# A change to a kernel

A Trainium2 kernel in Tile. Each change is traced through the code before it is run; then its result is given, and at the end why.

## The inputs

From the reference program:

~~~python
D_MODEL = 2048
BATCH = 1
SEQ = 256
DEPTH = 1
N_ATT_HEADS = 8
HEAD_DIM = 128
ATT_WIDTH = N_ATT_HEADS * HEAD_DIM
MOBA_BLOCK = 256
MOBA_TOPK = 3
Q_CHUNK = 128
N_SGU_GROUPS = 8
SGU_GROUP_DIM = 128
SGU_WIDTH = N_SGU_GROUPS * SGU_GROUP_DIM
SGU_CHUNK = 128
IN_SPLITS = (ATT_WIDTH, ATT_WIDTH, ATT_WIDTH, ATT_WIDTH,
             SGU_WIDTH, SGU_WIDTH, SGU_WIDTH,
             D_MODEL, D_MODEL)
IN_WIDTH = 4 * ATT_WIDTH + 3 * SGU_WIDTH + 2 * D_MODEL
EPS = 1e-6
NEG_INF = -1e30
kernel_name = "hybrid_moba_gmlp_gated_layer"
_drawn_inputs = setup_inputs
def setup_inputs(seed: int = 0) -> dict:
    key = jax.random.key(seed)
    ks = jax.random.split(key, 12)
    f32 = jnp.float32
    x = jax.random.normal(ks[0], (BATCH, SEQ, D_MODEL), f32)
    norm_g = 1.0 + 0.02 * jax.random.normal(ks[1], (DEPTH, D_MODEL), f32)
    w_in = jax.random.normal(ks[2], (DEPTH, D_MODEL, IN_WIDTH), f32) * D_MODEL ** -0.5
    q_norm_g = 1.0 + 0.02 * jax.random.normal(ks[3], (DEPTH, HEAD_DIM), f32)
    k_norm_g = 1.0 + 0.02 * jax.random.normal(ks[4], (DEPTH, HEAD_DIM), f32)
    sgu_norm_g = 1.0 + 0.02 * jax.random.normal(ks[5], (DEPTH, SGU_GROUP_DIM), f32)
    w_spatial = jax.random.normal(ks[6], (DEPTH, N_SGU_GROUPS, SGU_CHUNK, SGU_CHUNK), f32) * SGU_CHUNK ** -0.5
    b_spatial = 1.0 + 0.1 * jax.random.normal(ks[7], (DEPTH, N_SGU_GROUPS, SGU_CHUNK), f32)
    w_proj_a = jax.random.normal(ks[8], (DEPTH, ATT_WIDTH, D_MODEL), f32) * ATT_WIDTH ** -0.5
    w_proj_b = jax.random.normal(ks[9], (DEPTH, SGU_WIDTH, D_MODEL), f32) * SGU_WIDTH ** -0.5
    w_out = jax.random.normal(ks[10], (DEPTH, D_MODEL, D_MODEL), f32) * D_MODEL ** -0.5
    return {"x": x, "norm_g": norm_g, "w_in": w_in, "q_norm_g": q_norm_g,
            "k_norm_g": k_norm_g, "sgu_norm_g": sgu_norm_g, "w_spatial": w_spatial,
            "b_spatial": b_spatial, "w_proj_a": w_proj_a, "w_proj_b": w_proj_b,
            "w_out": w_out}
def setup_inputs(seed=0):
    import zlib
    import numpy as np
    out = dict(_drawn_inputs(seed))
    spreads = {}
    factors = {'norm_g': 6.342, 'q_norm_g': 8.0, 'k_norm_g': 8.0, 'sgu_norm_g': 8.0, 'b_spatial': 2.845}
    for name, (base, spread) in spreads.items():
        noise = np.random.default_rng([zlib.crc32(name.encode()), seed]).standard_normal(out[name].shape)
        drawn = base * np.exp(spread * noise) if base else spread * noise
        out[name] = __import__('jax').numpy.asarray(drawn.astype(out[name].dtype))
    for name, factor in factors.items():
        out[name] = (out[name] * factor).astype(out[name].dtype)
    return out
~~~

## The kernel

This version passes the check below.

~~~python
import inspect
from contextlib import ExitStack
import numpy as np
import concourse.bacc as bacc
import concourse.bass as bass
import concourse.tile as tile
from concourse import mybir
from concourse.bass_utils import run_bass_kernel_spmd
from concourse.masks import make_identity
from concourse._compat import with_exitstack
F32 = mybir.dt.float32
F32R = mybir.dt.float32r
BF16 = mybir.dt.bfloat16
U8 = mybir.dt.uint8
AF = mybir.ActivationFunctionType
ALU = mybir.AluOpType
AX = mybir.AxisListType
P = 128
S = 256
D = 2048
KT = D // P
H = 8
EPS = 1e-6
NEG_INF = -1e30
ATT_SCALE = P ** -0.5
WORDS = 2048
B = 512
COLS = {"q": 0, "k": 1024, "v": 2048, "za": 3072, "ub": 4096, "vb": 5120, "zb": 6144,
        "ga": 7168, "gb": 9216}
SK = (0, 1, 2, 3)
MIXED = (4, 5, 0, 1, 6, 2, 3, 7)
LATE = (5, 6, 0, 1, 2, 3, 4, 7)
GATE = (5, 0, 1, 6, 2, 3, 4, 7)
OUT = ((0, 1, 2, 4, 3, 5, 6, 7), (4, 0, 1, 5, 2, 3, 6, 7))
PLAIN = (0, 1, 2, 3, 4, 5, 6, 7)
GATE6 = (6, 0, 1, 2, 3, 4, 5, 7)
ORDER = {"vb": (4, 5, 6, 0, 1, 2, 3, 7)}
FIVE = ("g",)
SIX = ()
SCRATCH = ("vb", "ub", "zb", "g", "out")
NVEC = KT + 2 + H
def sevens(name, c):
    return SK + (4, 5)[:2 if name == "g" and c in SIX else name in FIVE]
def schedule():
    s = []
    def quad(name, c, order):
        s.extend(("quad", name, c, kp, n) for n, kp in enumerate(order))
    quad("q", 0, PLAIN)
    for name in ("k", "v", "za", "vb", "ub", "zb"):
        quad(name, 0, ORDER.get(name, MIXED))
    for c in range(4):
        quad("g", c, GATE6 if c in SIX else GATE)
        s.extend(("proj", "proj", c, q, q) for q in range(4))
    for c in range(2):
        quad("out", c, OUT[c])
    return s
@with_exitstack
def hybrid_layer_kernel(
    ctx: ExitStack,
    tc: tile.TileContext,
    w: bass.AP,
    xT: bass.AP,
    x: bass.AP,
    wsT: bass.AP,
    sg: bass.AP,
    out: bass.AP,
):
    nc = tc.nc
    G = schedule()
    NG = len(G)
    const = ctx.enter_context(tc.tile_pool(name="const", bufs=1))
    big = ctx.enter_context(tc.tile_pool(name="big", bufs=10))
    unit = ctx.enter_context(tc.tile_pool(name="unit", bufs=10))
    wpool = ctx.enter_context(tc.tile_pool(name="wpool", bufs=6))
    small = ctx.enter_context(tc.tile_pool(name="small", bufs=4))
    psum = ctx.enter_context(tc.tile_pool(name="psum", bufs=1, space=bass.MemoryType.PSUM))
    dram = ctx.enter_context(tc.tile_pool(name="dram", bufs=1, space=bass.MemoryType.DRAM))
    def slot(dtype, name):
        return big.tile([P, WORDS], dtype, tag="big", name=name)
    def u(name, dtype=F32):
        return unit.tile([P, B], dtype, tag="u", name=name)
    def bank(b, name):
        return psum.tile([P, B], F32, tag=f"b{b}", name=name)
    def f(ap):
        return ap.bitcast(F32)
    engines = (mybir.EngineType.SP, mybir.EngineType.Pool, mybir.EngineType.Activation, mybir.EngineType.DVE,
               mybir.EngineType.PE)
    ctx.enter_context(tc.manual_schedule(engines=set(engines)))
    raw, wh, wl, th, tl = {}, {}, {}, {}, {}
    pre = {}
    ring = [dram.tile([P, B], F32, tag=f"ring{n}", name=f"ring{n}") for n in range(10)]
    def strassen(i):
        if i >= NG or G[i][0] != "quad" or G[i][1] == G[0][1]:
            return False
        return G[i][3] in sevens(*G[i][1:3])
    def load_piece(i, a, b):
        nc.sync.dma_start(raw[i][:, a:b], w[i, :, a:b])
    def new_raw(i):
        raw[i] = wpool.tile([P, WORDS], F32, tag="raw", bufs=4, name=f"raw{i}")
    def pre_copy(i):
        if i < NG and strassen(i) and G[i][1] in SCRATCH:
            pre[i] = ring[len(pre) % len(ring)]
            nc.sync.dma_start(pre[i], w[i, :, 0:B])
    def pre_sum(i):
        if i in pre:
            nc.gpsimd.dma_start(pre[i], w[i, :, B:2 * B], accum_op=ALU.add)
    def load(i, pieces=1):
        if i >= NG:
            return
        new_raw(i)
        if i in pre:
            nc.sync.dma_start(raw[i][:, 0:B], pre[i])
            load_piece(i, B, WORDS)
            return
        n = WORDS // pieces
        for a in range(pieces):
            load_piece(i, a * n, (a + 1) * n)
    def halve(h, l, r):
        nc.scalar.copy(h, r)
        nc.vector.tensor_tensor(l, r, f(h), op=ALU.subtract)
    def split(i, pieces=1, js=None, mid=(), late=()):
        def run(hook):
            for fn, a in hook:
                fn(*a)
        if i >= NG:
            run(mid)
            run(late)
            return
        r = raw[i]
        if not strassen(i):
            if i not in wh:
                wh[i] = wpool.tile([P, WORDS], F32R, tag="wh", bufs=3, name=f"wh{i}")
                wl[i] = wpool.tile([P, WORDS], F32R, tag="wl", bufs=3, name=f"wl{i}")
            n = WORDS // pieces
            for j in js or range(pieces):
                sl = slice(j * n, (j + 1) * n)
                halve(wh[i][:, sl], wl[i][:, sl], r[:, sl])
            run(mid)
            run(late)
            return
        t = wpool.tile([P, 3 * B], F32, tag="t", bufs=1, name=f"t{i}")
        wh[i] = wpool.tile([P, WORDS], F32R, tag="wh", bufs=3, name=f"wh{i}")
        wl[i] = wpool.tile([P, WORDS], F32R, tag="wl", bufs=3, name=f"wl{i}")
        th[i] = wpool.tile([P, 3 * B], F32R, tag="th", bufs=3, name=f"th{i}")
        tl[i] = wpool.tile([P, 3 * B], F32R, tag="tl", bufs=2, name=f"tl{i}")
        T1, T2, T3 = (t[:, a * B:(a + 1) * B] for a in range(3))
        if i in pre:
            nc.scalar.copy(wh[i], r)
            run(mid)
        else:
            nc.scalar.copy(wh[i][:, B:], r[:, B:])
            run(mid)
            nc.vector.tensor_tensor(r[:, 0:B], r[:, 0:B], r[:, B:2 * B], op=ALU.add)
            nc.scalar.copy(wh[i][:, 0:B], r[:, 0:B])
        nc.vector.tensor_tensor(T2, r[:, 0:B], r[:, 2 * B:3 * B], op=ALU.add)
        nc.vector.tensor_tensor(T1, T2, r[:, B:2 * B], op=ALU.subtract)
        nc.vector.tensor_tensor(T3, T2, r[:, 3 * B:], op=ALU.add)
        nc.scalar.copy(th[i], t)
        run(late)
        nc.vector.tensor_tensor(wl[i], r, f(wh[i]), op=ALU.subtract)
        nc.vector.tensor_tensor(tl[i], t, f(th[i]), op=ALU.subtract)
    X = {}
    def heads(ap):
        return ap.rearrange("p (h d) -> p h d", d=P)
    xv = u("xv")
    vec0 = xv[:, 0:NVEC]
    vec = const.tile([P, NVEC], F32, name="vec")
    xt = [slot(F32, f"xt{i}").rearrange("p (k t) -> p k t", t=S) for i in range(2)]
    xh, xl = [], []
    def load_x(p0, p1):
        nc.sync.dma_start(xt[p0 // 8][:, p0 % 8:(p1 - 1) % 8 + 1, :],
                          xT[:, NVEC + p0 * S:NVEC + p1 * S].rearrange("p (k t) -> p k t", t=S))
    new_raw(0)
    nc.sync.dma_start(xv[:, 0:NVEC + S], xT[:, 0:NVEC + S])
    load_piece(0, 0, B)
    load_piece(0, B, 2 * B)
    load_x(1, 2)
    load_piece(0, 2 * B, WORDS)
    load_x(2, 4)
    load(1, pieces=2)
    load_x(4, 8)
    load(2, pieces=2)
    load_x(8, 10)
    load(3, pieces=2)
    load_x(10, 12)
    load_x(12, 16)
    xn = [slot(F32, f"xnat{m}") for m in range(2)]
    def load_nat():
        for m in range(2):
            nc.sync.dma_start(xn[m], x[m * P:(m + 1) * P, :])
    for i in range(2):
        xh.append(slot(F32R, f"xuh{i}").rearrange("p (k t) -> p k t", t=S))
        xl.append(slot(F32R, f"xul{i}").rearrange("p (k t) -> p k t", t=S))
    warm = unit.tile([P, B], BF16, tag="u", name="warm")
    nc.vector.memset(warm, 0.0)
    ps_w = bank(0, "ps_w")
    for _ in range(8):
        nc.tensor.matmul(ps_w, warm[:, 0:P], warm, start=True, stop=True)
    def split_x(kp, js=None):
        i, a = kp // 4, 2 * (kp % 4)
        for j in js or range(2):
            src = xv[:, NVEC:NVEC + S] if kp + j == 0 else xt[i][:, a + j, :]
            nc.scalar.activation(xt[i][:, a + j, :], src, AF.Copy, scale=vec0[:, 2 * kp + j:2 * kp + j + 1])
        sl = slice(a + js[0], a + js[0] + 1) if js else slice(a, a + 2)
        src = xt[i][:, sl, :]
        nc.scalar.copy(xh[i][:, sl, :], src)
        nc.vector.tensor_tensor(xl[i][:, sl, :], src, f(xh[i][:, sl, :]), op=ALU.subtract)
    ident = const.tile([P, P], F32, name="ident")
    make_identity(nc, ident)
    mhalf = const.tile([P, 8], F32, name="mhalf")
    nc.gpsimd.memset(mhalf[:, 0:4], -0.5)
    ninf = mhalf[:, 4:5]
    nc.gpsimd.memset(ninf, NEG_INF)
    tri_f = u("tri_f").rearrange("p (h t) -> p h t", t=P)
    nc.gpsimd.memset(tri_f, 1.0)
    nc.gpsimd.affine_select(out=tri_f, in_=tri_f, pattern=[[0, 4], [1, P]], base=0,
                            channel_multiplier=-1, compare_op=ALU.is_gt, fill=0.0)
    tri = const.tile([P, 4, P], U8, name="tri")
    nc.gpsimd.tensor_copy(tri, tri_f)
    gain = const.tile([P, P], F32, name="gain")
    def load_mix():
        X["ws"] = [u(f"ws{c}") for c in range(2)]
        for c in range(2):
            t = heads(X["ws"][c])
            nc.sync.dma_start(t, wsT[:, 4 * c:4 * c + 4, :])
        nc.sync.dma_start(gain, bass.AP(tensor=sg.tensor, offset=sg.offset, ap=[[0, P], [1, P]]))
    def causal_mix():
        for c in range(2):
            t = heads(X["ws"][c])
            nc.gpsimd.affine_select(out=t, in_=t, pattern=[[0, 4], [1, P]], base=0,
                                    channel_multiplier=-1, compare_op=ALU.is_ge, fill=0.0)
    rstd = const.tile([P, 2], F32, name="rstd")
    ssum = const.tile([P, 2], F32, name="ssum")
    def rsqrt(dst, src, n, count):
        ms = small.tile([P, 8], F32, tag="ms", name="ms")
        nc.vector.tensor_scalar(ms[:, :n], src, 1.0 / count, EPS, op0=ALU.mult, op1=ALU.add)
        nc.gpsimd.tensor_tensor(dst, ms[:, :n], mhalf[:, :n], op=ALU.pow)
    def stats():
        for m in range(2):
            nc.scalar.activation(xn[m], xn[m], AF.Square, accum_out=ssum[:, m:m + 1])
        rsqrt(rstd, ssum, 2, D)
    def spare(t):
        return t.rearrange("p (k h) t -> p k h t", h=2)[:, :, 0, P:]
    def forms_4():
        Fs = u("F4").rearrange("p (a k t) -> p a k t", a=4, t=P)
        four_forms(Fs, xt[1][:, 0:2, :])
        X["F4"] = Fs[:, :, 0]
    F5h, F5l = (const.tile([P, B], F32R, name=n).rearrange("p (a k t) -> p a k t", a=4, t=P) for n in ("F5h", "F5l"))
    def forms_5():
        Fs = u("F5").rearrange("p (a k t) -> p a k t", a=4, t=P)
        four_forms(Fs, xt[1][:, 2:4, :])
        nc.scalar.copy(F5h, Fs)
        nc.vector.tensor_tensor(F5l, Fs, f(F5h), op=ALU.subtract)
    def halves_4():
        nc.scalar.copy(spare(xh[0]), X["F4"])
        nc.vector.tensor_tensor(spare(xl[0]), X["F4"], f(spare(xh[0])), op=ALU.subtract)
    def forms(src, name):
        src = xt[0] if src == "x" else X[src, 0]
        Fs = slot(F32, f"F{name}").rearrange("p (a k t) -> p a k t", a=4, t=P)
        four_forms(Fs, src)
        X["F", name] = Fs
    def four_forms(Fs, src):
        X4 = src.rearrange("p (k h) t -> p k h t", h=2)
        a11, a12, a21, a22 = X4[:, :, 0, 0:P], X4[:, :, 1, 0:P], X4[:, :, 0, P:], X4[:, :, 1, P:]
        F = [Fs[:, a] for a in range(4)]
        nc.vector.tensor_tensor(F[0], a22, a21, op=ALU.subtract)
        nc.vector.scalar_tensor_tensor(F[1], F[0], -1.0, a11, op0=ALU.mult, op1=ALU.subtract)
        nc.vector.tensor_tensor(F[2], a11, a21, op=ALU.subtract)
        nc.vector.tensor_tensor(F[3], a12, F[1], op=ALU.add)
    def halves_h(name):
        Fh = X["Fh", name] = slot(F32R, f"Fh{name}").rearrange("p (a k t) -> p a k t", a=4, t=P)
        nc.scalar.copy(Fh, X["F", name])
    def halves_l(name):
        Fl = X["Fl", name] = slot(F32R, f"Fl{name}").rearrange("p (a k t) -> p a k t", a=4, t=P)
        nc.vector.tensor_tensor(Fl, X["F", name], f(X["Fh", name]), op=ALU.subtract)
    def three(acc, hi, lo, bh, bl, start, stop, first=False):
        order = ((lo, bh), (hi, bh), (hi, bl))
        if first:
            order = ((hi, bh), (lo, bh), (hi, bl))
        for n, (a, b) in enumerate(order):
            nc.tensor.matmul(acc, a, b, start=(start and n == 0), stop=(stop and n == 2))
    BLK = {"12": 0, "11": 1, "22": 2, "21": 3}
    def direct(L, hs, ls, i, kp, start, stop):
        t, a = kp // 4, 2 * (kp % 4)
        order = [(c, kh) for c in range(4) for kh in range(2)]
        if i == 0:
            order = [(c, kh) for kh in range(2) for col in (1, 0) for c in (col, 2 + col)]
        for c, kh in order:
            r, col = c // 2, c % 2
            hi = hs[t][:, a + kh, r * P:(r + 1) * P]
            lo = ls[t][:, a + kh, r * P:(r + 1) * P]
            o = BLK[f"{kh + 1}{col + 1}"] * B
            three(L[c], hi, lo, wh[i][:, o:o + B], wl[i][:, o:o + B], start[c == 3] and kh == 0, stop and kh == 1,
                  first=(i == 0))
    def seven(E, L, i, kp, first, last, started, hs, ls, Fh, Fl):
        a = 2 * (kp % 4)
        def A(kh, r):
            return hs[kp // 4][:, a + kh, r * P:(r + 1) * P], ls[kp // 4][:, a + kh, r * P:(r + 1) * P]
        def Fm(n):
            if G[i][1] != "out" and kp == 4:
                return spare(hs[0])[:, n], spare(ls[0])[:, n]
            if G[i][1] != "out" and kp == 5:
                return F5h[:, n, 0], F5l[:, n, 0]
            return Fh[:, n, kp % 4, :], Fl[:, n, kp % 4, :]
        def W(b):
            o = BLK[b] * B
            return wh[i][:, o:o + B], wl[i][:, o:o + B]
        def T(n):
            if n == 0:
                return W("12")
            return th[i][:, (n - 1) * B:n * B], tl[i][:, (n - 1) * B:n * B]
        for acc, (hi, lo), (bh, bl) in ((L[0], A(1, 0), W("21")), (L[1], Fm(3), W("22")), (E[0], A(0, 0), W("11")),
                                       (E[3], Fm(0), T(0)), (E[2], Fm(2), T(1)), (E[1], Fm(1), T(2)),
                                       (L[2], A(1, 1), T(3))):
            three(acc, hi, lo, bh, bl, first if any(acc is e for e in E) else not started, last and any(acc is e for e in E))
    def early(E, name, res=None):
        c11, h, c22, c12 = (u(f"{name}_{n}") for n in ("c11", "h", "c22", "c12"))
        nc.scalar.copy(c11, E[0])
        nc.vector.tensor_tensor(h, E[1], c11, op=ALU.add)
        nc.vector.tensor_tensor(c12, E[3], h, op=ALU.add)
        nc.vector.tensor_tensor(h, E[2], h, op=ALU.add)
        nc.vector.tensor_tensor(c22, E[3], h, op=ALU.add)
        if res:
            for t, r, op in ((c11, res[0], ALU.add), (c12, res[1], ALU.subtract), (h, res[2], ALU.add),
                             (c22, res[3], ALU.subtract)):
                nc.vector.tensor_tensor(t, t, r, op=op)
        return c11, c12, h, c22
    def final_one(L, e, j, sl=slice(0, B)):
        nc.vector.tensor_tensor(e[j][:, sl], L[j][:, sl], e[j][:, sl], op=ALU.subtract if j % 2 else ALU.add)
    def final(L, e):
        for j in range(4):
            final_one(L, e, j)
        c11, c12, h, c22 = e
        return [[c11, c12], [h, c22]]
    QUARTERS = ((0, 0), (1, 0), (0, 1), (1, 1))
    def squares(name, n):
        m, c = QUARTERS[n]
        C = X[name][m][c]
        ss = X["ss", name, n] = small.tile([P, 4], F32, tag="ss", bufs=8, name="ss")
        junk = u("junk")
        scale = rstd[:, m:m + 1] if name == "k" else 1.0
        for h in range(4):
            nc.scalar.activation(junk[:, h * P:(h + 1) * P], C[:, h * P:(h + 1) * P], AF.Square,
                                 scale=scale, accum_out=ss[:, h:h + 1])
    def root(name, n):
        X["rs", name, n] = small.tile([P, 4], F32, tag="rs", bufs=8, name="rs")
        rsqrt(X["rs", name, n], X["ss", name, n], 4, P)
    def norm(name, n):
        m, c = QUARTERS[n]
        C = X[name][m][c]
        rs = X["rs", name, n]
        if name == "k":
            nc.scalar.activation(rs, rs, AF.Copy, scale=rstd[:, m:m + 1])
        for h in range(4):
            sl = C[:, h * P:(h + 1) * P]
            nc.scalar.activation(sl, sl, AF.Copy, scale=rs[:, h:h + 1])
        if name == "vb":
            t = heads(C)
            nc.vector.tensor_tensor(t, t, gain[:, None, :].to_broadcast([P, 4, P]), op=ALU.mult)
    def func(name, fn):
        for m in range(2):
            for c in range(2):
                nc.scalar.activation(X[name][m][c], X[name][m][c], fn, scale=rstd[:, m:m + 1])
    def transpose4(b, src, name):
        ps = bank(b, name)
        for h in range(4):
            nc.tensor.transpose(ps[:, h * P:(h + 1) * P], src[:, h * P:(h + 1) * P], ident)
        return ps.rearrange("p (h t) -> p h t", t=P)
    def turn_qk(name, banks):
        dst = X[name + "T"] = slot(F32, name + "T").rearrange("p (h t) -> p h t", t=S)
        col = KT + (0 if name == "q" else 1)
        ps = [transpose4(banks[n], X[name][m][c], f"ps_{name}T{m}{c}") for n, (m, c) in enumerate(QUARTERS)]
        yield
        for (m, c), ps in zip(QUARTERS, ps):
            nc.scalar.activation(dst[:, 4 * c:4 * c + 4, m * P:(m + 1) * P], ps, AF.Copy, scale=vec[:, col:col + 1])
    def score(banks):
        X["S1"] = slot(F32, "S1").rearrange("p (h t) -> p h t", t=S)
        for hg in range(2):
            X["S0", hg] = u(f"S0{hg}").rearrange("p (h t) -> p h t", t=P)
        qT, kT = X["qT"], X["kT"]
        n = 0
        for hg in range(2):
            for c, b in ((0, 0), (1, 0), (1, 1)):
                ps = bank(banks[n % 4], f"ps_s{c}{hg}{b}")
                n += 1
                for h in range(4):
                    nc.tensor.matmul(ps[:, h * P:(h + 1) * P], qT[:, 4 * hg + h, c * P:(c + 1) * P],
                                     kT[:, 4 * hg + h, b * P:(b + 1) * P], start=True, stop=True)
                pv = ps.rearrange("p (h t) -> p h t", t=P)
                dst = X["S0", hg] if c == 0 else X["S1"][:, 4 * hg:4 * hg + 4, b * P:(b + 1) * P]
                nc.scalar.copy(dst, pv)
                if b == c:
                    nc.vector.copy_predicated(dst, tri, ninf[:, None, :].to_broadcast([P, 4, P]))
    def scores(hg, c):
        return X["S0", hg] if c == 0 else X["S1"][:, 4 * hg:4 * hg + 4, :]
    def soft_max(hg):
        for c in range(2):
            mx = small.tile([P, 4], F32, tag="mx", name="mx")
            nc.vector.reduce_max(mx, scores(hg, c), axis=AX.X)
            nm = X["nm", c, hg] = small.tile([P, 4], F32, tag="nm", name="nm")
            nc.vector.tensor_scalar_mul(nm, mx, -ATT_SCALE)
    def soft_exp(hg):
        for c in range(2):
            s = scores(hg, c)
            sm = X["sm", c, hg] = small.tile([P, 4], F32, tag="sm", name="sm")
            for h in range(4):
                nc.scalar.activation(s[:, h, :], s[:, h, :], AF.Exp, bias=X["nm", c, hg][:, h:h + 1],
                                     scale=ATT_SCALE, accum_out=sm[:, h:h + 1])
    def soft_sum(hg):
        for c in range(2):
            rc = X["rc", c, hg] = small.tile([P, 4], F32, tag="rc", bufs=4, name="rc")
            nc.vector.reciprocal(rc, X["sm", c, hg])
    def turn_p(hg, banks):
        pt = X["PT", hg] = slot(F32, f"PT{hg}")[:, 0:12 * P].rearrange("p (n h t) -> p n h t", n=3, t=P)
        PS = []
        for n, (c, b) in enumerate(((0, 0), (1, 0), (1, 1))):
            s = scores(hg, c)
            PS.append(bank(banks[n], f"ps_p{hg}{n}"))
            for h in range(4):
                nc.tensor.transpose(PS[n][:, h * P:(h + 1) * P], s[:, h, b * P:(b + 1) * P], ident)
        yield
        for n, (c, b) in enumerate(((0, 0), (1, 0), (1, 1))):
            ps = PS[n]
            nc.scalar.activation(pt[:, n], ps.rearrange("p (h t) -> p h t", t=P), AF.Copy, scale=rstd[:, b:b + 1])
    def attend(hg, banks):
        v, pt = X["v"], X["PT", hg]
        for c in range(2):
            ps = bank(banks[c], f"ps_a{hg}{c}")
            for h in range(4):
                sl = slice(h * P, (h + 1) * P)
                nc.tensor.matmul(ps[:, sl], pt[:, c, h, :], v[0][hg][:, sl], start=True, stop=(c == 0))
                if c == 1:
                    nc.tensor.matmul(ps[:, sl], pt[:, 2, h, :], v[1][hg][:, sl], start=False, stop=True)
            za = X["za"][c][hg]
            for h in range(4):
                sl = slice(h * P, (h + 1) * P)
                nc.scalar.activation(za[:, sl], za[:, sl], AF.Copy, scale=X["rc", c, hg][:, h:h + 1])
            with tc.high_priority():
                nc.vector.tensor_tensor(za, ps, za, op=ALU.mult)
    def mix(banks):
        PS = []
        for n, (m, c) in enumerate(QUARTERS):
            ps = bank(banks[n], f"ps_m{c}{m}")
            for j in range(4):
                sl = slice(j * P, (j + 1) * P)
                nc.tensor.matmul(ps[:, sl], X["ws"][c][:, sl], X["vb"][m][c][:, sl], start=True, stop=True)
            PS.append(ps)
        yield
        for c in range(2):
            for m in range(2):
                vn, ps = X["vb"][m][c], PS[2 * c + m]
                for j in range(4):
                    sl = slice(j * P, (j + 1) * P)
                    g = KT + 2 + 4 * c + j
                    nc.scalar.activation(vn[:, sl], ps[:, sl], AF.Identity, bias=vec[:, g:g + 1])
    def spatial():
        for m in range(2):
            for c in range(2):
                nc.vector.tensor_tensor(X["ub"][m][c], X["ub"][m][c], X["vb"][m][c], op=ALU.mult)
    def gate_b():
        for m in range(2):
            for c in range(2):
                nc.vector.tensor_tensor(X["zb"][m][c], X["zb"][m][c], X["ub"][m][c], op=ALU.mult)
    def halves(dst_h, dst_l, ps):
        nc.scalar.copy(dst_h, ps)
        nc.vector.tensor_tensor(dst_l, ps, f(dst_h), op=ALU.subtract)
    def turn_z(name, banks):
        X[name + "h"] = slot(F32R, name + "h").rearrange("p (k t) -> p k t", t=S)
        X[name + "l"] = slot(F32R, name + "l").rearrange("p (k t) -> p k t", t=S)
        ps = [transpose4(banks[n], X[name][m][c], f"ps_{name}{m}{c}") for n, (m, c) in enumerate(QUARTERS)]
        yield
        for (m, c), ps in zip(QUARTERS, ps):
            d = (slice(None), slice(4 * c, 4 * c + 4), slice(m * P, (m + 1) * P))
            halves(X[name + "h"][d], X[name + "l"][d], ps)
    def turn_m(c, ms, banks):
        i = c % 2
        for a in ("mh", "ml") + (("mf",) if i == 0 else ()):
            if (a, i) not in X:
                X[a, i] = slot(F32 if a == "mf" else F32R, f"{a}{i}").rearrange("p (k t) -> p k t", t=S)
        PS = [transpose4(b, X["m", c][m], f"ps_mT{c}{m}") for m, b in zip(ms, banks)]
        yield
        for m, ps in zip(ms, PS):
            d = (slice(None), slice(c // 2, 8, 2), slice(m * P, (m + 1) * P))
            if i == 0:
                nc.scalar.copy(X["mf", i][d], ps)
            if c == 0 and m == 1:
                continue
            halves(X["mh", i][d], X["ml", i][d], ps)
    def merge(c, Y):
        g = X["g", c]
        for m in range(2):
            nc.vector.tensor_tensor(g[m][0], Y[m], g[m][0], op=ALU.mult)
        for m in range(2):
            nc.vector.tensor_tensor(g[m][1], Y[2 + m], g[m][1], op=ALU.mult)
            nc.vector.tensor_tensor(g[m][0], g[m][0], g[m][1], op=ALU.add)
        X["m", c] = [g[0][0], g[1][0]]
    def mm_rows(acc, hl, i, kts, k0, first, last, by_row=False):
        order = [(kk, m) for kk in range(4) for m in range(2)]
        if by_row:
            order = [(kk, m) for m in range(2) for kk in range(4)]
        for kk, m in order:
            hi, lo = hl(k0 + kk, m)
            three(acc[m], hi, lo, wh[i][:, kk * B:(kk + 1) * B], wl[i][:, kk * B:(kk + 1) * B],
                  first and kk == 0, last and kk == 3)
    xres = {}
    def load_res(c):
        xres[c] = [u(f"xres{c}{j}") for j in range(4)]
        for j, t in enumerate(xres[c]):
            m, o = j // 2, (2 * c + j % 2) * B
            nc.scalar.dma_start(t, x[m * P:(m + 1) * P, o:o + B])
    def post_out(c, L, e):
        for j in range(4):
            m, o = j // 2, (2 * c + j % 2) * B
            pieces = 2 if (c, j) == (1, 3) else 1
            n = B // pieces
            for a in range(pieces):
                sl = slice(a * n, (a + 1) * n)
                final_one(L, e, j, sl)
                nc.sync.dma_start(out[m * P:(m + 1) * P, o + a * n:o + (a + 1) * n], e[j][:, sl])
    first = {}
    for i, g in enumerate(G):
        first.setdefault((g[1], g[2]), i)
    later = {}
    def at(i, fn, *a, when="post"):
        later.setdefault((i, when), []).append((fn, a))
    free = {}
    def aux(fn, *a, n0=0, n1=4):
        fn(*a, free["banks"][n0:n1])
    i0 = first["q", 0]
    at(i0 + 3, load_nat)
    at(i0 + 4, lambda: nc.scalar.copy(vec, vec0))
    at(i0 + 4, forms_4)
    at(i0 + 4, forms_5)
    at(i0 + 5, forms, "x", "x")
    at(i0 + 5, stats)
    at(i0 + 6, halves_h, "x")
    at(i0 + 6, halves_l, "x")
    at(i0 + 8, halves_4)
    def normalise(name, i):
        for n in range(4):
            at(i + n, squares, name, n)
            at(i + 1 + n, root, name, n)
            at(i + 2 + n, norm, name, n)
    i0 = first["k", 0]
    normalise("q", i0 + 1)
    i0 = first["v", 0]
    at(i0 + 0, turn_qk, "q", None)
    normalise("k", i0 + 1)
    i0 = first["za", 0]
    at(i0 + 0, turn_qk, "k", None)
    at(i0 + 1, score, None)
    for hg in range(2):
        at(i0 + 2 + hg, soft_max, hg)
        at(i0 + 3 + hg, soft_exp, hg, when="mid")
        at(i0 + 4 + hg, soft_sum, hg)
    i0 = first["vb", 0]
    at(i0 + 0, turn_p, 0, None)
    at(i0 + 0, func, "za", AF.Silu, when="mid")
    at(i0 + 1, turn_p, 1, None)
    at(i0 + 1, attend, 0, None)
    at(i0 + 2, attend, 1, None)
    at(i0 + 3, load_mix)
    i0 = first["ub", 0]
    at(i0 + 0, turn_z, "za", None)
    at(i0 + 0, causal_mix)
    at(i0 + 1, func, "vb", AF.Gelu_apprx_tanh, when="mid")
    normalise("vb", i0 + 2)
    i0 = first["zb", 0]
    at(i0 + 0, mix, None)
    at(i0 + 1, func, "ub", AF.Gelu_apprx_tanh, when="mid")
    at(i0 + 2, spatial)
    i0 = first["g", 0]
    at(i0 + 1, func, "zb", AF.Silu, when="mid")
    at(i0 + 5, gate_b)
    at(first["proj", 0] + 0, turn_z, "zb", "late")
    i0 = first["proj", 3]
    at(i0 - 1, turn_m, 0, (0, 1), "E23")
    at(i0 + 0, turn_m, 2, (0, 1), "L01")
    at(i0 + 1, forms, "mf", "m")
    at(i0 + 2, halves_h, "m", when="mid")
    at(i0 + 2, halves_l, "m")
    at(i0 + 2, turn_m, 1, (0, 1), "L23")
    i0 = first["out", 0]
    at(i0 + 0, turn_m, 3, (0,), "L3")
    at(i0 + 1, turn_m, 3, (1,), "L3")
    at(i0 + 2, load_res, 0)
    at(first["out", 1] - 1, load_res, 1)
    split_x(0, [0])
    split(0, 4, [0])
    split(0, 4, [1])
    split_x(0, [1])
    split(0, 4, [2])
    split(0, 4, [3])
    for kp in range(1, 4):
        split_x(kp)
        if kp < 2:
            split(kp, 4)
    def fac(name):
        if name == "out":
            return [X.get(("mh", i)) for i in range(2)], [X.get(("ml", i)) for i in range(2)]
        return xh, xl
    def direct22(i):
        return any(not strassen(j) for j in range(i - G[i][4], i))
    SOON = {first["proj", 3] + 3}
    E, L = [0, 2, 4, 3], [1, 5, 6, 7]
    e = None
    def take(i, when):
        return later.pop((i, when), [])
    def run(todo, i):
        for fn, a in todo:
            a = list(a)
            if a and fn in (turn_qk, score, turn_p, attend, turn_z, mix, turn_m):
                if a[-1] is None:
                    a[-1] = list(E)
                    if fn is turn_p and a[0] == 1:
                        a[-1] = [E[3], E[0], E[1]]
                    if fn is attend:
                        a[-1] = E[2 * a[0]:]
                elif a[-1] == "late":
                    a[-1] = E[2:4] + L[0:2]
                elif a[-1] == "E23":
                    a[-1] = E[2:4]
                elif a[-1] == "L01":
                    a[-1] = L[0:2]
                elif a[-1] == "L23":
                    a[-1] = L[2:4]
                elif a[-1] == "L3":
                    a[-1] = L[3:4]
            rest = fn(*a)
            if inspect.isgenerator(rest):
                next(rest)
                if fn in (turn_qk, turn_z, turn_m):
                    at(i + 1, next, rest, None, when="mid")
                else:
                    next(rest, None)
    for i, (kind, name, c, kp, n) in enumerate(G):
        if i:
            load(i + 3)
        pre_copy(i + 11)
        pre_sum(i + 8)
        plain = i < 8
        done = []
        if kind == "quad":
            if n == 0:
                if i and G[i - 1][0] == "quad":
                    E, L = L, E
                Lt = [bank(b, f"acc_{name}{c}_{j}") for j, b in enumerate(L[:3])]
                Et, begun = None, False
            if len(Lt) == 3 and (plain or not strassen(i)):
                Lt.append(bank(L[3], f"acc_{name}{c}_3"))
            if strassen(i) and Et is None:
                Et = [bank(b, f"seven_{name}{c}_{j}") for j, b in enumerate(E)]
            if strassen(i):
                left = [j for j in range(i + 1, i + 8 - n) if strassen(j)]
                f8 = "m" if name == "out" else "x"
                seven(Et, Lt, i, kp, not begun, not left, n > 0, *fac(name), X["Fh", f8], X["Fl", f8])
                begun = True
                if not left:
                    done.append(("early", Et, f"{name}{c}", xres.get(c) if name == "out" else None))
            else:
                direct(Lt, *fac(name), i, kp, (n == 0, not direct22(i)), n == 7)
            if n == 7:
                done.append(("quad", Lt))
        elif kind == "proj":
            if n % 2 == 0:
                Y = (Y if n else []) + [bank(E[n + m], f"y{n}_{c}{m}") for m in range(2)]
            z = ("za", "zb")[n // 2]
            def hl(k, m):
                return (X[z + "h"][:, k, m * P:(m + 1) * P], X[z + "l"][:, k, m * P:(m + 1) * P])
            mm_rows(Y[n // 2 * 2:], hl, i, None, 4 * (n % 2), n % 2 == 0, n % 2 == 1)
            if n == 3:
                done.append(("proj", Y))
        def evacuate(i=i, name=name, c=c, plain=plain, done=done):
            nonlocal e
            for what, *a in done:
                if what == "early":
                    e = early(*a)
                elif what == "proj":
                    merge(c, *a)
                elif plain:
                    X[name] = [[u(f"{name}{m}{j}") for j in range(2)] for m in range(2)]
                    for j in range(4):
                        nc.scalar.activation(X[name][j // 2][j % 2], a[0][j], AF.Copy, scale=rstd[:, j // 2:j // 2 + 1])
                elif name == "out":
                    post_out(c, a[0], e)
                elif name == "g":
                    X["g", c] = final(a[0], e)
                    at(i + 1, func, ("g", c), AF.Sigmoid, when="mid")
                else:
                    X[name] = final(a[0], e)
        run(take(i, "pre"), i)
        soon = i in SOON
        split(i + 2, 2 if i < 2 else 1, mid=take(i, "mid"), late=[(evacuate, ())] if soon else ())
        if i < 4:
            split_x(i + 4)
        if not soon:
            evacuate()
        run(take(i, "post"), i)
def weight_stream(w_in, w_proj_a, w_proj_b, w_out):
    g = []
    wi = w_in.reshape(KT, P, -1)
    wo = w_out.reshape(KT, P, -1)
    pa = w_proj_a.reshape(8, P, -1)
    pb = w_proj_b.reshape(8, P, -1)
    for kind, name, c, kp, n in schedule():
        if kind == "quad":
            if name == "g":
                c0 = [COLS["ga"] + c * B, COLS["gb"] + c * B]
            elif name == "out":
                c0 = [2 * c * B, (2 * c + 1) * B]
            else:
                c0 = [COLS[name], COLS[name] + B]
            src = wo if name == "out" else wi
            blk = {f"{a + 1}{b + 1}": src[kp + 8 * a, :, c0[b]:c0[b] + B] for a in range(2) for b in range(2)}
            g.append(np.concatenate([blk["12"], blk["11"], blk["22"], blk["21"]], axis=1))
        else:
            q = n % 2
            g.append((pa, pb)[n // 2][4 * q:4 * q + 4, :, c * B:(c + 1) * B].transpose(1, 0, 2).reshape(P, WORDS))
    return np.ascontiguousarray(np.stack(g))
def kernel(x, norm_g, w_in, q_norm_g, k_norm_g, sgu_norm_g, w_spatial, b_spatial,
           w_proj_a, w_proj_b, w_out):
    x = np.asarray(x)
    xs = x[0]
    pair = [kp + 8 * h for kp in range(8) for h in range(2)]
    ins = {
        "w": weight_stream(*(np.asarray(a)[0] for a in (w_in, w_proj_a, w_proj_b, w_out))),
        "xT": np.ascontiguousarray(np.concatenate(
            [np.asarray(norm_g)[0].reshape(KT, P)[pair].T, np.asarray(q_norm_g)[0][:, None],
             np.asarray(k_norm_g)[0][:, None], np.asarray(b_spatial)[0].T,
             xs.reshape(S, KT, P)[:, pair].transpose(2, 1, 0).reshape(P, KT * S)], axis=1)),
        "x": np.ascontiguousarray(xs),
        "wsT": np.ascontiguousarray(np.asarray(w_spatial)[0].transpose(2, 0, 1)),
        "sg": np.ascontiguousarray(np.asarray(sgu_norm_g)[0]),
    }
    nc = bacc.Bacc("TRN2", target_bir_lowering=False, num_devices=1, dynamic_dma_scratch_size=1024)
    args = [nc.dram_tensor(f"in_{n}", a.shape, mybir.dt.from_np(a.dtype), kind="ExternalInput").ap()
            for n, a in ins.items()]
    args.append(nc.dram_tensor("out_0", (S, D), F32, kind="ExternalOutput").ap())
    with tile.TileContext(nc) as tc:
        hybrid_layer_kernel(tc, *args)
    r = run_bass_kernel_spmd(nc, [{f"in_{n}": a for n, a in ins.items()}], core_ids=[0])
    return r.results[0]["out_0"].reshape(x.shape)
~~~

## The check

Each version is built for the chip and then run in the instruction-level simulator with its race detector on. The run must end, and the outputs must be finite and agree with the reference within bounds. A version can fail by a data race, a semaphore race, a deadlock, NaN or inf, wrong values, a read of memory that it has not written, or a refusal by the build. The simulator fills memory that was never written with NaN and refuses most reads of bytes that still belong to an earlier tile. Tile gives a tile its slot at its first write; tiles of one tag take their slots in the order in which the code first writes them, while other ready work may be reordered; a deadlock over slots is found when the kernel is built.

## Change 1, to the kernel above

~~~diff
--- before.py
+++ after.py
@@ -31,7 +31,7 @@
 MIXED = (4, 5, 0, 1, 6, 2, 3, 7)
 LATE = (5, 6, 0, 1, 2, 3, 4, 7)
 GATE = (5, 0, 1, 6, 2, 3, 4, 7)
-OUT = ((0, 1, 2, 4, 3, 5, 6, 7), (4, 0, 1, 5, 2, 3, 6, 7))
+OUT = ((3, 0, 1, 5, 2, 4, 6, 7), (4, 0, 1, 5, 2, 3, 6, 7))
 PLAIN = (0, 1, 2, 3, 4, 5, 6, 7)
 GATE6 = (6, 0, 1, 2, 3, 4, 5, 7)
 ORDER = {"vb": (4, 5, 6, 0, 1, 2, 3, 7)}
@@ -40,6 +40,8 @@
 SCRATCH = ("vb", "ub", "zb", "g", "out")
 NVEC = KT + 2 + H
 def sevens(name, c):
+    if name == "out":
+        return ((0, 1, 2, 4), SK)[c]
     return SK + (4, 5)[:2 if name == "g" and c in SIX else name in FIVE]
 def schedule():
     s = []
@@ -280,28 +282,30 @@
         for n, (a, b) in enumerate(order):
             nc.tensor.matmul(acc, a, b, start=(start and n == 0), stop=(stop and n == 2))
     BLK = {"12": 0, "11": 1, "22": 2, "21": 3}
-    def direct(L, hs, ls, i, kp, start, stop):
+    def direct(L, hs, ls, i, kp, start, stop, hook=None):
         t, a = kp // 4, 2 * (kp % 4)
         order = [(c, kh) for c in range(4) for kh in range(2)]
         if i == 0:
             order = [(c, kh) for kh in range(2) for col in (1, 0) for c in (col, 2 + col)]
-        for c, kh in order:
+        for j, (c, kh) in enumerate(order):
+            if hook and j == 6:
+                hook()
             r, col = c // 2, c % 2
             hi = hs[t][:, a + kh, r * P:(r + 1) * P]
             lo = ls[t][:, a + kh, r * P:(r + 1) * P]
             o = BLK[f"{kh + 1}{col + 1}"] * B
             three(L[c], hi, lo, wh[i][:, o:o + B], wl[i][:, o:o + B], start[c == 3] and kh == 0, stop and kh == 1,
                   first=(i == 0))
-    def seven(E, L, i, kp, first, last, started, hs, ls, Fh, Fl):
+    def seven(E, L, i, kp, first, last, started, hs, ls, Fh, Fl, hook=None):
         a = 2 * (kp % 4)
         def A(kh, r):
             return hs[kp // 4][:, a + kh, r * P:(r + 1) * P], ls[kp // 4][:, a + kh, r * P:(r + 1) * P]
         def Fm(n):
-            if G[i][1] != "out" and kp == 4:
+            if kp == 4 and G[i][1] != "out":
                 return spare(hs[0])[:, n], spare(ls[0])[:, n]
-            if G[i][1] != "out" and kp == 5:
+            if kp > 3:
                 return F5h[:, n, 0], F5l[:, n, 0]
-            return Fh[:, n, kp % 4, :], Fl[:, n, kp % 4, :]
+            return Fh[:, n, kp, :], Fl[:, n, kp, :]
         def W(b):
             o = BLK[b] * B
             return wh[i][:, o:o + B], wl[i][:, o:o + B]
@@ -309,9 +313,11 @@
             if n == 0:
                 return W("12")
             return th[i][:, (n - 1) * B:n * B], tl[i][:, (n - 1) * B:n * B]
-        for acc, (hi, lo), (bh, bl) in ((L[0], A(1, 0), W("21")), (L[1], Fm(3), W("22")), (E[0], A(0, 0), W("11")),
+        for j, (acc, (hi, lo), (bh, bl)) in enumerate(((L[0], A(1, 0), W("21")), (L[1], Fm(3), W("22")), (E[0], A(0, 0), W("11")),
                                        (E[3], Fm(0), T(0)), (E[2], Fm(2), T(1)), (E[1], Fm(1), T(2)),
-                                       (L[2], A(1, 1), T(3))):
+                                       (L[2], A(1, 1), T(3)))):
+            if hook and j == 5:
+                hook()
             three(acc, hi, lo, bh, bl, first if any(acc is e for e in E) else not started, last and any(acc is e for e in E))
     def early(E, name, res=None):
         c11, h, c22, c12 = (u(f"{name}_{n}") for n in ("c11", "h", "c22", "c12"))
@@ -475,6 +481,8 @@
     def turn_m(c, ms, banks):
         i = c % 2
         for a in ("mh", "ml") + (("mf",) if i == 0 else ()):
+            if i and "m4" not in X:
+                X["m4"] = u("m4").rearrange("p (h t) -> p h t", t=S)
             if (a, i) not in X:
                 X[a, i] = slot(F32 if a == "mf" else F32R, f"{a}{i}").rearrange("p (k t) -> p k t", t=S)
         PS = [transpose4(b, X["m", c][m], f"ps_mT{c}{m}") for m, b in zip(ms, banks)]
@@ -483,9 +491,18 @@
             d = (slice(None), slice(c // 2, 8, 2), slice(m * P, (m + 1) * P))
             if i == 0:
                 nc.scalar.copy(X["mf", i][d], ps)
+            else:
+                nc.scalar.copy(X["m4"][:, c // 2, m * P:(m + 1) * P], ps[:, 0, :])
             if c == 0 and m == 1:
                 continue
             halves(X["mh", i][d], X["ml", i][d], ps)
+    def forms_m4():
+        Fs = u("F4m").rearrange("p (a k t) -> p a k t", a=4, t=P)
+        four_forms(Fs, X["m4"])
+        X["F4m"] = Fs
+    def halves_m4():
+        nc.scalar.copy(F5h, X["F4m"])
+        nc.vector.tensor_tensor(F5l, X["F4m"], f(F5h), op=ALU.subtract)
     def merge(c, Y):
         g = X["g", c]
         for m in range(2):
@@ -581,8 +598,9 @@
     at(i0 + 2, halves_l, "m")
     at(i0 + 2, turn_m, 1, (0, 1), "L23")
     i0 = first["out", 0]
-    at(i0 + 0, turn_m, 3, (0,), "L3")
-    at(i0 + 1, turn_m, 3, (1,), "L3")
+    at(i0 + 0, turn_m, 3, (0, 1), "E01", when="in")
+    at(i0 + 1, forms_m4)
+    at(i0 + 2, halves_m4)
     at(i0 + 2, load_res, 0)
     at(first["out", 1] - 1, load_res, 1)
     split_x(0, [0])
@@ -606,7 +624,7 @@
     e = None
     def take(i, when):
         return later.pop((i, when), [])
-    def run(todo, i):
+    def run(todo, i, hold=None):
         for fn, a in todo:
             a = list(a)
             if a and fn in (turn_qk, score, turn_p, attend, turn_z, mix, turn_m):
@@ -618,6 +636,8 @@
                         a[-1] = E[2 * a[0]:]
                 elif a[-1] == "late":
                     a[-1] = E[2:4] + L[0:2]
+                elif a[-1] == "E01":
+                    a[-1] = E[0:2]
                 elif a[-1] == "E23":
                     a[-1] = E[2:4]
                 elif a[-1] == "L01":
@@ -629,7 +649,9 @@
             rest = fn(*a)
             if inspect.isgenerator(rest):
                 next(rest)
-                if fn in (turn_qk, turn_z, turn_m):
+                if hold:
+                    at(i, next, rest, None, when=hold)
+                elif fn in (turn_qk, turn_z, turn_m):
                     at(i + 1, next, rest, None, when="mid")
                 else:
                     next(rest, None)
@@ -640,6 +662,9 @@
         pre_sum(i + 8)
         plain = i < 8
         done = []
+        inner = take(i, "in")
+        def inside(inner=inner, i=i):
+            run(inner, i, "pre")
         if kind == "quad":
             if n == 0:
                 if i and G[i - 1][0] == "quad":
@@ -653,12 +678,12 @@
             if strassen(i):
                 left = [j for j in range(i + 1, i + 8 - n) if strassen(j)]
                 f8 = "m" if name == "out" else "x"
-                seven(Et, Lt, i, kp, not begun, not left, n > 0, *fac(name), X["Fh", f8], X["Fl", f8])
+                seven(Et, Lt, i, kp, not begun, not left, n > 0, *fac(name), X["Fh", f8], X["Fl", f8], inside)
                 begun = True
                 if not left:
                     done.append(("early", Et, f"{name}{c}", xres.get(c) if name == "out" else None))
             else:
-                direct(Lt, *fac(name), i, kp, (n == 0, not direct22(i)), n == 7)
+                direct(Lt, *fac(name), i, kp, (n == 0, not direct22(i)), n == 7, inside)
             if n == 7:
                 done.append(("quad", Lt))
         elif kind == "proj":
~~~

### Trace

1. The hunks, in order.
   - `OUT[0]` becomes `(3, 0, 1, 5, 2, 4, 6, 7)`: the group order of the first output quad.
   - `sevens` gives `out` c=0 the set `(0, 1, 2, 4)` and c=1 `SK`.
   - `direct` gets a hook at its index 6. `seven` gets one at index 5.
   - `Fm` uses `F5h`/`F5l` for every `kp > 3` except the `kp == 4` case outside `out`, and indexes `Fh` by `kp`.
   - `turn_m` for odd c creates unit tile `m4` and copies `ps[:, 0, :]` into it. `forms_m4` and `halves_m4` build the forms of pair 4 in `F5h`/`F5l` (unit tile `F4m`).
   - `turn_m` 3 moves to `when="in"` of the first out group, on banks `E[0:2]`. The forms follow at +1 and +2.
   - `run` gains `hold` and "E01"; the main loop gains `inner`/`inside` and passes it as the hook.

2. Which `out` groups are direct? Let o = `first["out", 0]`. `strassen` tests `G[i][3] in sevens(...)`. For c=0 this gives o: kp 3 direct; o+1: 0 seven; o+2: 1 seven; o+3: 5 direct; o+4: 2 seven; o+5: 4 seven; o+6 and o+7: 6, 7 direct. In the earlier version kp 0 to 3 were all seven in both out quads, so pair 3 of tile 0 is newly read by `direct`.

3. Does the form lookup hold outside `out`? In `sevens`, `(4, 5)[:name in FIVE]` gives `(4,)` for g and nothing for the others, `SIX` being empty. So g's kp=4 takes `spare`, no x group takes `F5h`, and kp below 4 equals `kp % 4`. Reusing `F5h` for m then destroys nothing that is still needed.

4. Is `m4` the right data? `turn_m` c places head h at position `2*h + c//2` of tile `c % 2`. Position 0 of tile 1 is c=1, h=0, and position 1 is c=3, h=0. The copy writes `X["m4"][:, c // 2, m * P:...]` from `ps[:, 0, :]`, so it holds both halves for both m. `m4` is [P, 2, 256], `four_forms` sees k=1, and `Fs` is [P, 4, 1, 128], matching `F5h`. The copy is ScalarE from PSUM into SBUF, which the Trainium skill's PSUM page allows. The forms run at o+1 and the halves at o+2, ahead of the seven for kp=4 at o+5.

5. Hook and banks. At o, n=0 and `G[o-1]` is a proj, so E and L do not swap. `acc_out0_*` take `L[0:3]`, and `L[3]` is appended because the group is direct. The transposes take `E[0]` and `E[1]`, last held by y0 of proj 3; `merge` reads those in iteration o-1, through `late`. `X["m", 3]` is set there, before the hook runs. `run(inner, i, "pre")` queues the generator's remainder for "pre" of the same i, and `take(i, "pre")` comes just after the matmuls. `Et` claims the E banks only at o+1, after that evacuation. `mh1` is thus complete before kp=5 at o+3.

6. Could unit slots deadlock (10)?
   - At o-1 `mid`, first write of `m4`: four `g` tiles of c=3, two of m1, `m4`: 7.
   - At o+1: `m4` and `F4m`, with m3's two tiles already finished.
   - At o+2: `F4m` plus four `xres`.
   - At o+5: four `xres` and four from `early`: 8.
   - At o+7: four of `e` and four new `xres`: 8.

   All stay under 10. The `big` pool gets no new tile.

7. Weight tiles. `th` has 3 buffers and `tl` 2; seven groups come as 0, 1 then 2, 4, shorter than the run 2, 3, 4 in `GATE`. `split(i + 2)` waits at most on the matmuls of group i, issued earlier. `ring` has ten tiles; a `pre` entry lives from i-11 to i-3, and fewer than ten seven groups fall in that window. `Lt` starts: at n=0 `direct22` looks over an empty range, so `start` is `(True, True)`; later groups start nothing in L. The E banks start at o+1, where `begun` is False. Accumulation flags are sound.

8. Now the operands of the direct group at o. kp=3 gives `t, a = 0, 6`. The order runs c = 0..3 with kh = 0, 1, and r = c // 2. For c=2, kh=0 it reads `hs[0][:, 6, 128:256]` and `ls[0][:, 6, 128:256]`, that is `mh0` and `ml0` at position 6, columns 128 to 255. Who writes them?

9. Writers of `mh0`/`ml0` are only the `halves(X["mh", i][d], X["ml", i][d], ps)` calls in `turn_m` with c=0 and c=2. Position 6 is in `slice(0, 8, 2)`, so it belongs to c=0; c=2 covers 1, 3, 5, 7. Columns 128 to 255 mean m=1. For c=0, m=1 the code says `if c == 0 and m == 1: continue`, and the diff leaves that line as context. Only `mf` receives that quarter.

10. Did anything make that skip safe for kp=3? `seven` reads `A(1, 0)`, `A(0, 0)` and `A(1, 1)`, never `A(0, 1)`. So the quarter kh=0, r=1 was unneeded while all of kp 0 to 3 went through `seven`. `direct` at kp=3 needs it for c=2 and c=3. `spare` fills the same positions, but only of `xh[0]`/`xl[0]`, which are different tiles. No other write exists.

11. What is in those bytes? `mh0` and `ml0` come from the `big` tag, whose ten slots have already held xt, xn, the x halves and later tiles. The region therefore still belongs to an earlier tile, or is unwritten. The first such matmul is `three(L[2], hi, lo, ...)`, which reads `lo` first. It runs on every schedule, whatever the timing.

12. Remaining places. The out c=1 quad has direct kp 4 to 7 in tile 1; `turn_m` 1 and 3 write every quarter there, since the skip is for c=0 alone. `kp=4` in c=1 is direct, so it does not use `F5h`. No further fault there.

13. Weighing: slots, banks, hook order and the new forms close. The certain fault is the read of `ml0`/`mh0` position 6, columns 128 to 255, by the direct kp=3 group, with no write of those bytes anywhere. No build refusal or slot cycle was found to precede it. The forecast is that the simulator stops at that read as memory unwritten by its tile.

Verdict before the run: it reads memory that it has not written, or goes out of bounds (chance of passing: 3 in 100).

### Result

The version read memory that it had not written, or went out of bounds.

~~~text
RuntimeError: Attempt to read data for sbuf tensor ml0_4370 (id: 593) accessed memory that's potentially conflicting with
  - xul0_114 (line 81, id: 17)
~~~

## Trying a fix

Steps 9 to 11 found it: `ml0` in the message is the tile whose position 6, columns 128 to 255, `continue` leaves unwritten, and `xul0` is the earlier tile there. The repair must write both `mh0` and `ml0`; removing the obsolete skip does so and keeps the new order.

~~~diff
--- before.py
+++ after.py
@@ -494,6 +494,4 @@
             else:
                 nc.scalar.copy(X["m4"][:, c // 2, m * P:(m + 1) * P], ps[:, 0, :])
-            if c == 0 and m == 1:
-                continue
             halves(X["mh", i][d], X["ml", i][d], ps)
     def forms_m4():
~~~

Both m quarters of c=0 now get halves, so `direct` at kp=3 finds every operand written before the first out group. The patch adds no tile and no first write; it adds one read of an already held bank by each of ScalarE and VectorE. Slots, accumulation flags and the hook order recount cleanly. The remaining risk is a second fault hidden later in the out quad, which weighs little. Chance of passing: 91 in 100.

The patched version passed the check.

The pass confirms that the missing halves were the fault and that none hid behind it under this check; the patched version was not run on a chip. The patch cures the fault, since real data now fills the quarter. It keeps the whole change and gives up only the saved work: positions 0, 2 and 4 at m=1 are written though no group reads them. Writing head 3 alone at that place would suffice.

## Why change 1 failed

The rule comes from the check: the simulator refuses most reads of bytes that still belong to an earlier tile, this matmul's among them, so each quarter that such a matmul reads must first be written by its own tile.

Before change 1 the skip was safe because, in `out`, kp 0 to 3 all went through `seven`, which never takes `A(0, 1)`.

On a chip (not run) the code shows leftover bytes entering `L[2]` and `L[3]`, hence wrong values in output rows 128 to 255.

The trace in hindsight. The forecast was right. Steps 8 to 10 decided it and hold: pair 3 was followed into `direct`, the position was computed, and its only possible write was found behind `continue`. Step 11 left open whether the bytes belong "to an earlier tile, or is unwritten"; the message settles it for an earlier tile. The failing version was built and reached the simulator, which bears out step 6's finding of no slot deadlock. The bank, hook and `F5h` checks of steps 3 to 5 and 7 were not settled by that stopped run; the patched version keeps those lines and passed, which agrees with them and with the trace naming no second fault.

To carry over. When a change moves a block from a path that reads only some quarters of an operand to one that reads all of them, look for writes that were skipped because the old path never needed them, and match each quarter read to its writer.
